# A change to a kernel

A Trainium2 kernel in Tile for eight cores. Each change is traced through the code before it is run; then its result is given, and at the end why.

## The inputs

From the reference program:

~~~python
D_MODEL = 1024
BATCH = 1
SEQ = 256
DEPTH = 2
D_MIX = D_MODEL
GLA_HEADS = 4
GLA_DV = D_MIX // 2 // GLA_HEADS
GLA_DK = GLA_DV // 2
GLA_RANK = 16
GLA_GATE_NORM = 16.0
HG_HEADS = 4
HG_DK = 128
HG_DV = D_MIX // 2 // HG_HEADS
CHUNK = 64
D_FF_DENSE = 2816
N_EXPERTS = 8
TOP_K = 2
D_FF_EXPERT = 3584
PLE_DIM = 256
EPS = 1e-6
HEAD_EPS = 1e-5
F_MIN = 1e-6
GLA_QK = GLA_HEADS * GLA_DK
GLA_V = GLA_HEADS * GLA_DV
HG_K = HG_HEADS * HG_DK
HG_V = HG_HEADS * HG_DV
IN_SPLIT_SIZES = (GLA_QK, GLA_QK, GLA_V, GLA_V, GLA_RANK, GLA_RANK,
                  HG_K, HG_K, HG_K, HG_V, HG_V)
D_IN_PROJ = sum(IN_SPLIT_SIZES)
kernel_name = "hybrid_gla_hgrn2_moe_bidir_encoder"
_drawn_inputs = setup_float32
def setup_float32(seed: int = 0) -> dict:
    key = jax.random.key(0)
    ks = jax.random.split(key, 24)
    f32 = jnp.float32
    def nrm(k, shape, fan_in):
        return jax.random.normal(k, shape, f32) * (fan_in ** -0.5)
    def gain(k, shape):
        return 1.0 + 0.05 * jax.random.normal(k, shape, f32)
    n_dense = (DEPTH + 1) // 2
    n_moe = DEPTH // 2
    return {
        "x": jax.random.normal(ks[0], (BATCH, SEQ, D_MODEL), f32),
        "p": jax.random.normal(ks[1], (DEPTH, BATCH, SEQ, PLE_DIM), f32),
        "w_in": nrm(ks[2], (DEPTH, D_MODEL, D_IN_PROJ), D_MODEL),
        "gla_wg2": nrm(ks[3], (DEPTH, 2, GLA_RANK, GLA_QK), GLA_RANK),
        "gla_bg": 0.1 * jax.random.normal(ks[4], (DEPTH, 2, GLA_QK), f32),
        "hg_lb_logits": jax.random.normal(ks[5], (DEPTH, 2, HG_K), f32),
        "gla_onorm": gain(ks[6], (DEPTH, GLA_DV)),
        "hg_onorm": gain(ks[7], (DEPTH, HG_DV)),
        "w_out": nrm(ks[8], (DEPTH, D_MIX, D_MODEL), D_MIX),
        "norm_mix": gain(ks[9], (DEPTH, D_MODEL)),
        "norm_ffn": gain(ks[10], (DEPTH, D_MODEL)),
        "w_dense_gate": nrm(ks[11], (n_dense, D_MODEL, D_FF_DENSE), D_MODEL),
        "w_dense_up": nrm(ks[12], (n_dense, D_MODEL, D_FF_DENSE), D_MODEL),
        "w_dense_down": nrm(ks[13], (n_dense, D_FF_DENSE, D_MODEL), D_FF_DENSE),
        "w_router": nrm(ks[14], (n_moe, D_MODEL, N_EXPERTS), D_MODEL),
        "w_exp_gate": nrm(ks[15], (n_moe, N_EXPERTS, D_MODEL, D_FF_EXPERT), D_MODEL),
        "w_exp_up": nrm(ks[16], (n_moe, N_EXPERTS, D_MODEL, D_FF_EXPERT), D_MODEL),
        "w_exp_down": nrm(ks[17], (n_moe, N_EXPERTS, D_FF_EXPERT, D_MODEL), D_FF_EXPERT),
        "w_ple_proj": nrm(ks[18], (DEPTH, PLE_DIM, D_MODEL), PLE_DIM),
        "w_ple_gate": nrm(ks[19], (DEPTH, D_MODEL, D_MODEL), D_MODEL),
        "norm_ple": gain(ks[20], (DEPTH, D_MODEL)),
        "norm_final": gain(ks[21], (D_MODEL,)),
    }
def setup_float32(seed=0):
    import zlib
    import numpy as np
    out = dict(_drawn_inputs(seed))
    spreads = {}
    factors = {}
    for name, (base, spread) in spreads.items():
        noise = np.random.default_rng([zlib.crc32(name.encode()), seed]).standard_normal(out[name].shape)
        drawn = base * np.exp(spread * noise) if base else spread * noise
        out[name] = __import__('jax').numpy.asarray(drawn.astype(out[name].dtype))
    for name, factor in factors.items():
        out[name] = (out[name] * factor).astype(out[name].dtype)
    return out
def setup_inputs():
    return {k: jnp.asarray(v).astype(jnp.bfloat16) for k, v in setup_float32(0).items()}
~~~

## The kernel

This version passes the check below. Parts that the changes do not touch are left out, as marked.

~~~python
import numpy as np
import concourse.bass as bass
from concourse import mybir
BF = mybir.dt.bfloat16
F32 = mybir.dt.float32
AF = mybir.ActivationFunctionType
ALU = mybir.AluOpType
EX = ("core_a", "core_b", "hbm")
GROUPS = [list(range(8))]
D = 1024
HALVES = (64, 32, 16, 8, 4)
def input_shard_spec():
# ... lines 13 to 18 left out
        "w_exp_down": (None, EX, None, None),
    }
def _decay_consts():
    T = 256
    s = np.arange(T)[:, None]
    t = np.arange(T)[None, :]
    def level(h):
        a = (t // (2 * h)) * 2 * h
        up = t >= a + h
        return np.where(up, (s >= a + h) & (s <= t), (s > t) & (s <= a + h - 1)).astype(np.float32)
    def pair(h):
# ... lines 30 to 45 stand in the diff
        cols += [on]
        out.append(np.concatenate(cols, axis=1))
    return np.stack(out)
def kernel(tc, ins, outs):
    import ml_dtypes
# ... lines 51 to 58 stand in the diff
    iotc = nc.inline_tensor(np.tile(np.arange(128, dtype=np.float32), (128, 1)), name="iota_const")
    selc = nc.inline_tensor(np.repeat(np.eye(8, dtype=np.float32)[:, None, :], 128, axis=1).copy(), name="sel_const")
    pid = nc.sync.partition_id()
    head = pid // 2
    dirn = pid % 2
    with (
        tc.sbuf_pool(name="keep", bufs=1) as keep,
        tc.sbuf_pool(name="wts", bufs=1) as wp,
        tc.sbuf_pool(name="exps", bufs=3) as ep,
        tc.sbuf_pool(name="work", bufs=1) as wk,
        tc.sbuf_pool(name="work2", bufs=1) as wk2,
        tc.psum_pool(name="ps", bufs=1) as pp,
    ):
        nc.scalar.preload_act_table_set("natural_log_exp_and_others")
        gates = []
        def dma(out, in_):
            d = nc.sync.dma_start(out=out, in_=in_)
            if gates:
                g = gates.pop()
                tc.add_manual_dep(
                    d.ins, g.ins.name, mybir.DependencyInfo(mybir.DependencyClass.Sync, mybir.DependencyReason.DATA), reason="weights after the exchange"
                )
            return d
# ... lines 82 to 96 stand in the diff
        def load_win(l):
# ... lines 98 to 117 stand in the diff
            src = ins[name][l].rearrange("(k p) c -> p k c", p=128)
            for i in range(4):
                dma(out=w[:, 2 * i : 2 * i + 2, :], in_=src[:, 2 * i : 2 * i + 2, :])
            return w
        def load_ple(l):
            pj = wp.tile([128, 2, 1024], BF, name="wplp", tag="wplp")
            dma(out=pj[:], in_=ins["w_ple_proj"][l].rearrange("(k p) c -> p k c", p=128))
            return load_square("w_ple_gate", l, "wple"), pj
        idn = keep.tile([128, 128], BF, name="idn")
        sdma(out=idn[:], in_=eye[:, :])
        rows = keep.tile([128, 128], BF, name="rows")
        nc.vector.memset(rows[:], 0.0)
        r0 = 0
        for nm in ("norm_mix", "norm_ffn", "norm_ple"):
            sdma(out=rows[r0 : r0 + 16, :], in_=ins[nm][:, :].rearrange("l (k c) -> (l k) c", c=128))
            r0 += 16
        sdma(out=rows[48:56, :], in_=ins["norm_final"][:].rearrange("(k c) -> k c", c=128))
        sdma(out=rows[56:58, :], in_=ins["gla_onorm"][:, :])
        sdma(out=rows[58:60, :], in_=ins["hg_onorm"][:, :])
# ... lines 137 to 145 stand in the diff
        lbcols = keep.tile([2, 128], BF, name="lbcols")
        lsrc = ins["hg_lb_logits"][:, bass.ds(dirn, 1), bass.ds(head * 128, 128)]
        dma(out=lbcols[:], in_=lsrc.rearrange("l o c -> (l o) c"))
        dma(out=lbrows[:], in_=lsrc.rearrange("l o c -> o l c"))
        sel = keep.tile([128, 8], F32, name="sel")
        dma(out=sel[:], in_=selc[bass.ds(pid, 1)].rearrange("o p e -> (o p) e"))
        wr = keep.tile([128, 8, 8], BF, name="wr")
        dma(out=wr[:], in_=ins["w_router"][0].rearrange("(k p) e -> p k e", p=128))
        tri = keep.tile([128, 128], BF, name="tri")
        dma(out=tri[:], in_=tric[:, :])
        iot = keep.tile([128, 128], F32, name="iot")
        dma(out=iot[:], in_=iotc[:, :])
        wdg = wp.tile([128, 8, 352], BF, name="wdg")
        dma(out=wdg[:], in_=ins["w_dense_gate"][0].rearrange("(k p) f -> p k f", p=128))
        wdu = wp.tile([128, 8, 352], BF, name="wdu")
        dma(out=wdu[:], in_=ins["w_dense_up"][0].rearrange("(k p) f -> p k f", p=128))
        wdd = wp.tile([128, 3, 1024], BF, name="wdd")
        dma(out=wdd[:, 0:2, :], in_=ins["w_dense_down"][0, 0:256, :].rearrange("(k p) c -> p k c", p=128))
        dma(out=wdd[0:96, 2, :], in_=ins["w_dense_down"][0, 256:352, :])
# ... lines 165 to 176 left out
        vecs = keep.tile([128, 128], F32, name="vecs")
# ... lines 178 to 182 left out
        def rstd_of(ps, eps, dst, scale=1.0):
# ... lines 184 to 194 left out
        uT = wk.tile([128, 8, 256], BF, name="uT", tag="t4b")
# ... lines 196 to 218 left out
        lbc = keep.tile([128, 4], F32, name="lbc")
# ... lines 220 to 228 left out
        pt = one()
        nc.tensor.matmul(pt[:, 0:256], ones[0:1, :], lbrows[:].rearrange("p a b -> p (a b)"), start=True, stop=True)
        lbt = keep.tile([128, 4, 128], F32, name="lbt")
        nc.vector.tensor_copy(lbt[:, 0:2, :].rearrange("p a b -> p (a b)"), pt[:, 0:256])
        nc.vector.tensor_tensor(lbt[:, 0, :], lbt[:, 0, :], lbt[:, 1, :], ALU.subtract)
        nc.vector.tensor_scalar(lbt[:, 0, :], lbt[:, 0, :], 40.0, -40.0, ALU.min, ALU.max)
        nc.scalar.activation(lbt[:, 1, :], lbt[:, 0, :], AF.Exp)
        nc.vector.tensor_scalar(lbt[:, 2, :], lbt[:, 1, :], 1.0, None, ALU.add)
        nc.vector.reciprocal(lbt[:, 2, :], lbt[:, 2, :])
        nc.vector.tensor_tensor(lbt[:, 3, :], lbt[:, 1, :], lbt[:, 2, :], ALU.mult)
        def local_norm(wvec, dst):
            sq = wk2.tile([128, 8, 32], BF, name="sq")
            nc.vector.tensor_tensor(sq[:], hres[:], hres[:], ALU.mult)
            p = one()
            for k in range(8):
                nc.tensor.matmul(p[:, 0:32], onesd[:], sq[:, k, :], start=k == 0, stop=k == 7)
            rr = wk2.tile([128, 32], F32, name="rr")
            rstd_of(p[:, 0:32], epsD[:], rr[:])
            hw = wk2.tile([128, 8, 32], F32, name="hw")
# ... lines 248 to 367 stand in the diff
            nc.vector.tensor_tensor(osq[:], of, of, ALU.mult)
            pn = one()
# ... lines 370 to 376 stand in the diff
            for m in range(8):
                for c in range(8):
                    mm(pm[:, 32 * m : 32 * m + 32], wout[:, c, 128 * m : 128 * m + 128], y[:, c % 4, c // 4, :], start=c == 0, stop=c == 7)
# ... lines 380 to 386 stand in the diff
                    mm(pr[:, 32 * m : 32 * m + 32], pj[:, c, 128 * m : 128 * m + 128], pT[:, l, c, :], start=c == 0, stop=c == 1)
            prs = wk2.tile([128, 256], F32, name="prs", tag="osum")
            nc.scalar.copy(prs[:], pr[:, 0:256])
            local_norm(nple(l), u3[:])
            pg = one()
            for m in range(8):
                for c in range(8):
                    mm(pg[:, 32 * m : 32 * m + 32], w[:, c, 128 * m : 128 * m + 128], u3[:, c, :], start=c == 0, stop=c == 7)
            gz = wk2.tile([128, 256], F32, name="gz")
            nc.vector.tensor_scalar(gz[:], pg[:, 0:256], -44.0, None, ALU.max)
            nc.scalar.activation(gz[:], gz[:], AF.Exp, scale=-1.0)
            nc.scalar.activation(gz[:], gz[:], AF.Ln, bias=1.0)
            nc.scalar.activation(gz[:], gz[:], AF.Exp, scale=-1.0)
            nc.vector.tensor_tensor(gz[:], gz[:], prs[:], ALU.mult)
            nc.vector.tensor_tensor(hf, hf, gz[:], ALU.add)
        arrived = {}
        def gather(dst, src, name, pat="R p f -> S p R f"):
            cc.remote_dma_broadcast_einops(dst, src, remote_sem=sem[name], repeat=pat)
            cc.wait_inc(sem[name], 16, acquire=[dst])
        def glu(dst, pg, n, parts):
            zg = wk2.tile([128, 256], F32, name="zg", bufs=2)
            eg = wk2.tile([128, 256], F32, name="eg", bufs=2)
            P = slice(0, parts)
            nc.vector.tensor_scalar(zg[P, 0:n], pg[P, 0, :], -44.0, None, ALU.max)
            nc.scalar.activation(eg[P, 0:n], zg[P, 0:n], AF.Exp, scale=-1.0)
            nc.scalar.activation(eg[P, 0:n], eg[P, 0:n], AF.Ln, bias=1.0)
            nc.scalar.activation(eg[P, 0:n], eg[P, 0:n], AF.Exp, scale=-1.0)
            nc.vector.tensor_tensor(zg[P, 0:n], zg[P, 0:n], pg[P, 1, :], ALU.mult)
            nc.vector.tensor_tensor(dst, zg[P, 0:n], eg[P, 0:n], ALU.mult)
        def fold_partials(l, part):
            cc.remote_dma_broadcast_einops(recv_p[l][:].rearrange("p r a b -> p r (a b)"), part, remote_sem=sem["p%d" % l], rearrange="R p S f -> S p R f")
            cc.wait_inc(sem["p%d" % l], 16, acquire=[recv_p[l][:]])
            p = one()
# ... lines 420 to 432 stand in the diff
            rall = lambda t: t[:].rearrange("p r a b -> p r (a b)")
            mixer(0, lambda k, j=None: uT[:, k, :] if j is None else uT[:, k, 128 * j : 128 * j + 128], *win0, wout0)
            gates.append(arrived["o0"])
            ple0 = load_ple(0)
            v = wk2.tile([128, 8, 32], BF, name="v")
            local_norm(nffn(0), v[:])
            gather(rall(recv_v[0]), flat(v[:]), "v0")
            hid = wk.tile([128, 3, 256], BF, name="hid")
            for f in range(3):
                n = 128 if f < 2 else 96
                pg = one()[:].rearrange("p (a b) -> p a b", a=2)
                for i, w in enumerate((wdg, wdu)):
                    for k in range(8):
                        mi = nc.tensor.matmul(pg[0:n, i, :], w[:, k, 128 * f : 128 * f + n], recv_v[0][:, :, k, :], start=k == 0, stop=k == 7)
                        if f == 0 and i == 0 and k == 0:
                            gates.append(mi)
                            win1 = load_win(1)
# ... lines 450 to 456 stand in the diff
                        n = 128 if f < 2 else 96
                        nc.tensor.matmul(pd[:, 256 * i : 256 * i + 256], wdd[0:n, f, 128 * m : 128 * m + 128], hid[0:n, f, :], start=f == 0, stop=f == 2)
                srcp = pd[:, 0:512].rearrange("p (m s t) -> p s m t", m=2, t=32)
                dstp = part[:, :, 2 * mp : 2 * mp + 2, :]
                if mp % 2:
                    nc.vector.tensor_copy(dstp, srcp)
                else:
                    nc.scalar.copy(dstp, srcp)
            fold_partials(0, rall(part))
            gates.append(arrived["p0"])
            wout1 = load_square("w_out", 1, "wout")
            ple(0, *ple0)
            u1 = wk2.tile([128, 8, 32], BF, name="u1")
            local_norm(vecs[:, 8:16], u1[:])
            gather(recv_u[:], u1[:], "u", "R p k t -> S p k R t")
# ... lines 472 to 502 stand in the diff
            nc.vector.tensor_copy(lg[:].rearrange("p a b -> p (a b)"), prt[:, 0:16])
            vtok = wk.tile([128, 2, 1024], BF, name="vtok", tag="t4a")
            for j in range(2):
                pv = bigE()
                for k in range(8):
                    nc.tensor.matmul(pv[:, 128 * k : 128 * k + 128], vT(k, j), idn[:], start=True, stop=True)
                nc.scalar.copy(vtok[:, j, :], pv[:])
            mx = wk.tile([128, 2, 8], F32, name="mx")
            sc = wk.tile([128, 5, 2], F32, name="sc")
            ex = wk.tile([128, 2, 2, 8], F32, name="ex")
            for j in range(2):
                nc.vector.max(mx[:, j, :], lg[:, j, :])
            b28 = [128, 2, 8]
            nc.vector.tensor_tensor(ex[:, 0], lg[:], mx[:, :, 0:1].to_broadcast(b28), ALU.subtract)
            nc.vector.tensor_tensor(sc[:, 0, :], mx[:, :, 1], mx[:, :, 0], ALU.subtract)
            nc.scalar.activation(ex[:, 0], ex[:, 0], AF.Exp)
            nc.scalar.activation(sc[:, 1, :], sc[:, 0, :], AF.Exp)
            nc.vector.tensor_tensor(ex[:, 1], lg[:], mx[:, :, 1:2].to_broadcast(b28), ALU.is_ge)
            nc.vector.tensor_tensor(ex[:, 1], ex[:, 1], sel[:].unsqueeze(1).to_broadcast(b28), ALU.mult)
            mown = sc[:, 2, :]
# ... lines 523 to 529 stand in the diff
            nc.tensor.matmul(ppos[:, 2:3], ones[:], mbf[:, 0:1], start=True, stop=False)
            nc.tensor.matmul(ppos[:, 2:3], ones[:], mbf[:, 1:2], start=False, stop=True)
            pos = wk.tile([128, 4], F32, name="pos")
            nc.vector.tensor_copy(pos[:, 0:3], ppos[:, 0:3])
            cnt = wk.tile([128, 1], mybir.dt.int32, name="cnt")
            nc.vector.tensor_copy(cnt[:], pos[:, 2:3])
            gow = sc[:, 3, :]
            nc.vector.tensor_tensor(ex[:, 0], ex[:, 0], ex[:, 1], ALU.mult)
            nc.vector.reduce_sum(gow, ex[:, 0], axis=mybir.AxisListType.X)
            nc.vector.tensor_scalar(sc[:, 1, :], sc[:, 1, :], 1.0, None, ALU.add)
            nc.vector.reciprocal(sc[:, 4, :], sc[:, 1, :])
            nc.vector.tensor_tensor(gow, gow, sc[:, 4, :], ALU.mult)
            part = wk.tile([128, 8, 8, 32], BF, name="part", tag="t4c")
            def expert_pass(i0, get_unit):
                mm = nc.tensor.matmul
                if i0:
                    nc.vector.tensor_scalar(pos[:, 0:2], pos[:, 0:2], float(-i0), None, ALU.add)
                st = wk.tile([128, 2, 128], BF, name="st")
                sgt = wk.tile([128, 2, 128], BF, name="sgt")
                for j in range(2):
                    nc.vector.tensor_scalar(st[:, j, :], iot[:], pos[:, j : j + 1], mown[:, j : j + 1], ALU.is_equal, ALU.mult)
                vg = wk.tile([128, 8, 128], BF, name="vg", tag="t2a")
                pv = bigE()
                for k in range(8):
                    for j in range(2):
                        mm(pv[:, 128 * k : 128 * k + 128], vtok[:, j, 128 * k : 128 * k + 128], st[:, j, :], start=j == 0, stop=j == 1)
                nc.scalar.copy(vg[:, 0:4, :].rearrange("p a b -> p (a b)"), pv[:, 0:512])
# ... lines 557 to 563 stand in the diff
                nc.scalar.copy(gt[:], pg[:, 0:256])
                yp = bigE()
                def down(fp, he, ed_):
                    for f in range(2):
                        for n in range(2):
                            mm(yp[:, 512 * n : 512 * n + 512], he[:, 128 * f : 128 * f + 128], ed_[:, f, 512 * n : 512 * n + 512], start=fp == 0 and f == 0, stop=fp == 13 and f == 1)
                late = None
                for fp in range(14):
                    eg_, eu_, ed_ = get_unit(fp)
                    pgu = one()[:].rearrange("p (a b) -> p a b", a=2)
                    for i, w in enumerate((eg_, eu_)):
                        for f in range(2):
                            for k in range(8):
                                mm(pgu[:, i, 128 * f : 128 * f + 128], w[:, k, 128 * f : 128 * f + 128], vg[:, k, :], start=k == 0, stop=k == 7)
                    he = wk2.tile([128, 256], BF, name="he", bufs=2)
                    glu(he[:], pgu, 256, 128)
                    if late:
                        down(*late)
                    late = (fp, he, ed_)
                down(*late)
                ys = wk.tile([128, 1024], BF, name="ys", tag="t4b")
# ... lines 585 to 591 stand in the diff
                    srcp = pd[:, 0:512].rearrange("p (m s t) -> p s m t", m=2, t=32)
                    dstp = part[:, :, 2 * mp : 2 * mp + 2, :]
                    if i0:
                        nc.vector.tensor_tensor(dstp, dstp, srcp, ALU.add)
                    elif mp % 2:
                        nc.vector.tensor_copy(dstp, srcp)
# ... lines 598 to 603 stand in the diff
            local_norm(nfin, fin[:])
            pf = one()
            for k in range(8):
                q = k // 2
# ... lines 608 to 613 stand in the diff
~~~

## The check

Each version is built for the chip and then run in the instruction-level simulator with its race detector on. The run must end, and the outputs must be finite and agree with the reference within bounds. A version can fail by a data race, a semaphore race, a deadlock, NaN or inf, wrong values, a read of memory that it has not written, or a refusal by the build. The simulator fills memory that was never written with NaN and refuses most reads of bytes that still belong to an earlier tile. Tile gives a tile its slot at its first write; tiles of one tag take their slots in the order in which the code first writes them, while other ready work may be reordered; a deadlock over slots is found when the kernel is built.

## Change 1, to the kernel above

~~~diff
--- before.py
+++ after.py
@@ -30,16 +30,17 @@
         return ((s // (2 * h) == t // (2 * h)) & (s % (2 * h) < h) & (t % (2 * h) >= h)).astype(np.float32)
     r = (t // 4) * 4 + 1
     diag = ((s > r) & (s <= t)).astype(np.float32) - ((s > t) & (s <= r)).astype(np.float32)
-    w = [diag] + [level(h) for h in HALVES] + [-diag]
-    m = [((s // 4 == t // 4) & (s <= t)).astype(np.float32)] + [pair(h) for h in HALVES]
+    lv = [level(h) for h in HALVES]
+    m = [pair(h) for h in HALVES] + [((s // 4 == t // 4) & (s <= t)).astype(np.float32)]
     cross = level(128)
     out = []
     for d in range(2):
         f = (lambda a: a) if d == 0 else (lambda a: a[::-1, ::-1])
-        cols = [f(a)[:128, :128] for a in w]
-        c = f(cross)
-        cols += [c[:128, :128], c[128:, 128:]]
-        cols += [f(a)[:128, :128] for a in m]
+        lo = lambda a: f(a)[:128, :128]
+        hi = lambda a: f(a)[128:, 128:]
+        cols = [lo(-diag), lo(cross)] + [lo(a) for a in lv] + [lo(diag)]
+        cols += [lo(-diag), hi(cross), lo(lv[0]), lo(lv[1])]
+        cols += [lo(a) for a in m]
         on = np.ones((128, 128), np.float32)
         on[:, 0] = d == 0
         on[:, 1] = d == 1
@@ -51,8 +52,8 @@
     nc = tc.nc
     out = outs[0]
     bf = ml_dtypes.bfloat16
-    NPL = 16
-    NPRE = 3
+    NPL = 19
+    OVERFLOW = False
     dcon = nc.inline_tensor(_decay_consts().astype(bf), name="decay_consts")
     eye = nc.inline_tensor(np.eye(128, dtype=np.float32).astype(bf), name="eye_const")
     tric = nc.inline_tensor(np.triu(np.ones((128, 128), np.float32), 1).astype(bf), name="tri_const")
@@ -82,15 +83,13 @@
         sdma = nc.scalar.dma_start
         def bigE():
             return pp.tile([128, 1024], F32, name="E", tag="E", bufs=2)
-        def bigS():
-            return pp.tile([128, 1024], F32, name="S", tag="S", bufs=1)
         def one():
-            return pp.tile([128, 512], F32, name="s1", tag="s1", bufs=2)
+            return pp.tile([128, 512], F32, name="b", tag="b", bufs=4)
         recv_o = [keep.tile([128, 8, 3, 32], BF, name=f"recv_o{l}") for l in range(2)]
         recv_v = [keep.tile([128, 8, 8, 32], BF, name=f"recv_v{l}") for l in range(2)]
         recv_p = [keep.tile([128, 8, 8, 32], BF, name=f"recv_p{l}") for l in range(2)]
         recv_u = keep.tile([128, 8, 8, 32], BF, name="recv_u")
-        recv_f = keep.tile([128, 8, 256], BF, name="recv_f")
+        recv_f = recv_u[:].rearrange("p k r t -> p k (r t)")
         xt = wk.tile([128, 2, 1024], BF, name="xt", tag="t4a")
         for j in range(2):
             dma(out=xt[:, j, :], in_=ins["x"][0, 128 * j : 128 * j + 128, :])
@@ -98,20 +97,20 @@
             w = wp.tile([128, 8, 784], BF, name="win", tag="win")
             src = ins["w_in"][l].rearrange("(k p) c -> p k c", p=128)
             segs = [
-                (384, 64, 256 + head * 64),
-                (448, 16, 1536 + dirn * 16),
-                (256, 128, 2080 + head * 128 + dirn * 512),
-                (464, 64, head * 64),
-                (528, 128, 1568 + head * 128),
-                (128, 128, 512 + head * 128),
-                (0, 128, 3104 + head * 128),
+                (0, 16, 1536 + dirn * 16),
+                (16, 64, 256 + head * 64),
+                (80, 64, head * 64),
+                (144, 128, 2080 + head * 128 + dirn * 512),
+                (272, 128, 1568 + head * 128),
+                (400, 128, 512 + head * 128),
+                (528, 128, 3104 + head * 128),
                 (656, 128, 1024 + head * 128 + dirn * 2592),
             ]
             for o, n, c in segs:
                 dma(out=w[:, :, o : o + n], in_=src[:, :, bass.ds(c, n)])
             g2 = wp.tile([128, 64], BF, name="wg2", tag="wg2")
-            dma(out=g2[64:80, :], in_=ins["gla_wg2"][l, bass.ds(dirn, 1), :, bass.ds(head * 64, 64)].rearrange("o r c -> (o r) c"))
-            dma(out=g2[80:81, :], in_=ins["gla_bg"][l, bass.ds(dirn, 1), bass.ds(head * 64, 64)])
+            dma(out=g2[0:16, :], in_=ins["gla_wg2"][l, bass.ds(dirn, 1), :, bass.ds(head * 64, 64)].rearrange("o r c -> (o r) c"))
+            dma(out=g2[16:17, :], in_=ins["gla_bg"][l, bass.ds(dirn, 1), bass.ds(head * 64, 64)])
             return w, g2
         def load_square(name, l, tag):
             w = wp.tile([128, 8, 1024], BF, name=tag, tag=tag)
@@ -137,9 +136,9 @@
         win0 = load_win(0)
         dc = keep.tile([128, NPL, 128], BF, name="dc")
         dma(out=dc[:], in_=dcon[bass.ds(dirn, 1)].rearrange("o s (a t) -> (o s) a t", t=128))
-        xown = wk.tile([32, 1024], BF, name="xown")
+        xown = wk.tile([32, 1024], BF, name="xown", tag="z")
         dma(out=xown[:], in_=ins["x"][0, bass.ds(pid * 32, 32), :])
-        pown = wk.tile([32, 2, 256], BF, name="pown")
+        pown = wk.tile([32, 2, 256], BF, name="pown", tag="e")
         dma(out=pown[:], in_=ins["p"][:, 0, bass.ds(pid * 32, 32), :].rearrange("l t c -> t l c"))
         wout0 = load_square("w_out", 0, "wout")
         lbrows = keep.tile([1, 2, 128], BF, name="lbrows")
@@ -248,120 +247,156 @@
             nc.gpsimd.tensor_tensor(hw[:], hres[:], wvec.unsqueeze(2).to_broadcast([128, 8, 32]), ALU.mult)
             nc.vector.tensor_tensor(dst, hw[:], rr[:].unsqueeze(1).to_broadcast([128, 8, 32]), ALU.mult)
         def mixer(l, u, win, g2, wout, first_mm=None):
-            b1 = bigE()
-            b2 = bigE()
-            b3 = bigS()
             mm = nc.tensor.matmul
-            tok = [b2[:, 512:896], b3[:, 0:384]]
+            as3 = lambda a: a.rearrange("p (s t) -> p s t", t=32)
+            send = wk2.tile([128, 8, 3, 32], BF, name="send")
+            pa = one()
+            for k in range(8):
+                mi = mm(pa[0:16, 0:256], win[:, k, 0:16], u(k), start=k == 0, stop=k == 7)
+                if first_mm and k == 0:
+                    first_mm(mi)
+            ph = one()
             for j in range(2):
                 for k in range(8):
-                    mi = mm(tok[j], u(k, j), win[:, k, 0:384], start=k == 0, stop=k == 7)
-                    if first_mm and j == 0 and k == 0:
-                        first_mm(mi)
-            fm = [(b1[0:80, 0:256], 384, 464), (b1[0:64, 256:512], 464, 528), (b1[:, 512:768], 528, 656), (b1[:, 768:1024], 656, 784), (b2[:, 0:256], 256, 384)]
-            for o, c0, c1 in fm:
+                    mm(ph[:, 128 * j : 128 * j + 128], u(k, j), win[:, k, 144:272], start=k == 0, stop=k == 7)
+            glr = wk2.tile([32, 256], BF, name="glr")
+            nc.vector.memset(glr[:], 1.0)
+            nc.vector.tensor_copy(glr[0:16, :], pa[0:16, 0:256])
+            for j in range(2):
+                mm(pa[:, 256 + 64 * j : 320 + 64 * j], glr[0:17, 128 * j : 128 * j + 128], g2[0:17, :], start=True, stop=True)
+            ga = pa[:, 256:384]
+            pk = one()
+            for c, w0, sw in ((0, 16, 0), (128, 16, 1), (256, 80, 0)):
                 for k in range(8):
-                    mm(o, win[:, k, c0:c1], u(k), start=k == 0, stop=k == 7)
-            gk = wk2.tile([128, 256], BF, name="gk")
-            nc.vector.memset(gk[64:96, :], 1.0)
-            nc.vector.tensor_copy(gk[0:80, :], b1[0:80, 0:256])
-            gq = wk2.tile([64, 256], BF, name="gq")
-            nc.scalar.activation(gq[:], b1[0:64, 256:512], AF.Copy, scale=0.125)
-            ga = b2[:, 256:384]
-            for j in range(2):
-                mm(ga[:, 64 * j : 64 * j + 64], gk[64:81, 128 * j : 128 * j + 128], g2[64:81, :], start=True, stop=True)
-            vv = wk2.tile([128, 2, 256], BF, name="vv")
-            for j in range(2):
-                nc.scalar.copy(vv[:, j, :], tok[j][:, 0:256])
+                    for j in range(2):
+                        mm(pk[64 * j : 64 * j + 64, c : c + 128], win[:, k, w0 : w0 + 64], u(k, 1 - j if sw else j), start=k == 0, stop=k == 7, tile_position=(0, 64 * j))
+            gm = wk2.tile([128, 3, 128], F32, name="gm")
+            nc.scalar.activation(gm[:, 1, :], ga, AF.Abs)
+            nc.vector.tensor_scalar(gm[:, 0, :], ga, -460.0, 0.0, ALU.max, ALU.min)
+            nc.scalar.activation(gm[:, 1, :], gm[:, 1, :], AF.Exp, scale=-1.0)
+            nc.scalar.activation(gm[:, 2, :], gm[:, 1, :], AF.Ln, bias=1.0)
+            gg = wk2.tile([128, 2, 64], BF, name="gg")
+            nc.vector.tensor_tensor(gg[:].rearrange("p a b -> p (a b)"), gm[:, 0, :], gm[:, 2, :], ALU.subtract)
             z = wk.tile([128, 1024], F32, name="z")
-            for j in range(2):
-                nc.vector.tensor_scalar(z[:, 768 + 128 * j : 896 + 128 * j], tok[j][:, 256:384], -44.0, None, ALU.max)
-            nc.vector.tensor_scalar(z[:, 0:512], b1[:, 512:1024], -44.0, None, ALU.max)
-            nc.vector.tensor_scalar(z[:, 512:768], b2[:, 0:256], -44.0, None, ALU.max)
             e = wk.tile([128, 1024], F32, name="e")
             sg = wk.tile([128, 1024], F32, name="sg")
-            ln = sg
             gh = wk2.tile([128, 2, 128], BF, name="gh")
             ghf = gh[:].rearrange("p a b -> p (a b)")
             t4 = slice(768, 1024)
+            nc.vector.tensor_scalar(z[:, t4], ph[:, 0:256], -44.0, None, ALU.max)
             nc.scalar.activation(e[:, t4], z[:, t4], AF.Exp, scale=-1.0)
-            nc.scalar.activation(ln[:, t4], e[:, t4], AF.Ln, bias=1.0)
+            nc.scalar.activation(sg[:, t4], e[:, t4], AF.Ln, bias=1.0)
             if l == 0:
-                nc.vector.tensor_scalar(ghf, ln[:, t4], -1.0, float(np.log(1e-6)), ALU.mult, ALU.max)
+                nc.vector.tensor_scalar(ghf, sg[:, t4], -1.0, float(np.log(1e-6)), ALU.mult, ALU.max)
             else:
-                nc.scalar.activation(sg[:, t4], ln[:, t4], AF.Exp, scale=-1.0)
+                nc.scalar.activation(sg[:, t4], sg[:, t4], AF.Exp, scale=-1.0)
                 s3 = sg[:, t4].rearrange("p (a b) -> p a b", a=2)
                 nc.vector.tensor_tensor(s3, s3, lbt[:, 3:4, :].to_broadcast([128, 2, 128]), ALU.mult)
                 nc.vector.tensor_tensor(s3, s3, lbt[:, 2:3, :].to_broadcast([128, 2, 128]), ALU.add)
                 nc.vector.tensor_scalar(sg[:, t4], sg[:, t4], 1e-6, None, ALU.max)
                 nc.scalar.activation(ghf, sg[:, t4], AF.Ln)
-            gm = wk2.tile([128, 3, 128], F32, name="gm")
-            nc.vector.tensor_scalar(gm[:, 0, :], ga, -460.0, 0.0, ALU.max, ALU.min)
-            nc.scalar.activation(gm[:, 1, :], ga, AF.Abs)
-            nc.scalar.activation(gm[:, 1, :], gm[:, 1, :], AF.Exp, scale=-1.0)
-            nc.scalar.activation(gm[:, 2, :], gm[:, 1, :], AF.Ln, bias=1.0)
-            gg = wk2.tile([128, 2, 64], BF, name="gg")
-            nc.vector.tensor_tensor(gg[:].rearrange("p a b -> p (a b)"), gm[:, 0, :], gm[:, 2, :], ALU.subtract)
-            t3 = slice(0, 768)
-            nc.scalar.activation(e[:, t3], z[:, t3], AF.Exp, scale=-1.0)
-            nc.scalar.activation(ln[:, t3], e[:, t3], AF.Ln, bias=1.0)
-            nc.scalar.activation(sg[:, t3], ln[:, t3], AF.Exp, scale=-1.0)
+            gkq = wk2.tile([128, 3, 128], BF, name="gkq")
+            nc.vector.tensor_copy(gkq[:, 0:2, :].rearrange("p a b -> p (a b)"), pk[:, 0:256])
+            nc.scalar.activation(gkq[:, 2, :], pk[:, 256:384], AF.Copy, scale=0.125)
+            pf = one()
+            for o, c0 in ((0, 144), (256, 272)):
+                for k in range(8):
+                    mm(pf[:, o : o + 256], win[:, k, c0 : c0 + 128], u(k), start=k == 0, stop=k == 7)
             hq = wk2.tile([128, 256], BF, name="hq")
             hk = wk2.tile([128, 256], BF, name="hk")
-            send = wk2.tile([128, 8, 3, 32], BF, name="send")
-            nc.vector.scalar_tensor_tensor(hq[:], z[:, 0:256], 128.0**-0.5, sg[:, 0:256], ALU.mult, ALU.mult)
-            omlb = 1.0 if l == 0 else lbc[:, 3:4]
-            nc.vector.scalar_tensor_tensor(hk[:], e[:, 512:768], omlb, sg[:, 512:768], ALU.mult, ALU.mult)
-            as3 = lambda a: a.rearrange("p (s t) -> p s t", t=32)
-            nc.gpsimd.tensor_tensor(send[:, :, 2, :], as3(z[:, 256:512]), as3(sg[:, 256:512]), ALU.mult)
-            for kind in range(2):
-                dk = 64 if kind == 0 else 128
-                g = gg if kind == 0 else gh
-                q = gq if kind == 0 else hq
-                kk = gk if kind == 0 else hk
-                vo = 128 if kind == 0 else 0
-                qt = wk2.tile([128, 2, 7, 128], BF, name="qt")
-                kt = wk2.tile([128, 2, 7, 128], BF, name="kt")
+            t2 = slice(0, 512)
+            nc.vector.tensor_scalar(z[:, t2], pf[:], -44.0, None, ALU.max)
+            nc.scalar.activation(e[:, t2], z[:, t2], AF.Exp, scale=-1.0)
+            nc.scalar.activation(sg[:, t2], e[:, t2], AF.Ln, bias=1.0)
+            nc.scalar.activation(sg[:, t2], sg[:, t2], AF.Exp, scale=-1.0)
+            def exps(pe, out, lw, j, n, pos):
+                mm(pe[:, 0:512], lw, dc[:, 0:4, :] if j == 0 else dc[:, 8:12, :], start=True, stop=True, **pos)
+                mm(pe[:, 512:1024], lw, dc[:, 4:8, :], start=True, stop=True, **pos)
+            pe = bigE()
+            for j in range(2):
+                exps(pe[64 * j : 64 * j + 64, :], None, gg[:, j, :], j, 64, dict(tile_position=(0, 64 * j)))
+            for j in range(2):
+                mm(pa[64 * j : 64 * j + 64, 384:512], gg[:, 1 - j, :], dc[:, 9 if j == 0 else 1, :], start=True, stop=True, tile_position=(0, 64 * j))
+            ee = wk2.tile([128, 8, 128], BF, name="ee", bufs=3)
+            nc.scalar.activation(ee[:].rearrange("p a b -> p (a b)"), pe[:], AF.Exp, scale=1.0 / 16)
+            ex = wk2.tile([128, 128], BF, name="ex")
+            nc.scalar.activation(ex[:], pa[:, 384:512], AF.Exp, scale=1.0 / 16)
+            qt = wk2.tile([128, 1, 7, 128], BF, name="qt")
+            kt = wk2.tile([128, 1, 7, 128], BF, name="kt")
+            b7 = [128, 7, 128]
+            nc.vector.tensor_tensor(qt[:, 0], ee[:, 1:8, :], gkq[:, 2:3, :].to_broadcast(b7), ALU.mult)
+            nc.vector.tensor_tensor(kt[:, 0], ee[:, 0:7, :], gkq[:, 0:1, :].to_broadcast(b7), ALU.mult)
+            nc.vector.tensor_tensor(kt[:, 0, 1, :], ex[:], gkq[:, 1, :], ALU.mult)
+            pv = one()
+            for j in range(2):
+                for k in range(8):
+                    mm(pv[:, 256 * j : 256 * j + 256], u(k, j), win[:, k, 400:656], start=k == 0, stop=k == 7)
+            vv = wk2.tile([128, 2, 256], BF, name="vv")
+            nc.scalar.copy(vv[:].rearrange("p a b -> p (a b)"), pv[:])
+            def attend(kind, kk, qq):
+                vo = 128 * kind
+                px = one()
                 for j in range(2):
-                    pe = bigE()
-                    pe3 = pe[0:dk, :]
-                    lw = g[:, j, :]
-                    mm(pe3[:, 0:512], lw, dc[:, 0:4, :], start=True, stop=True)
-                    mm(pe3[:, 512:768], lw, dc[:, 4:6, :], start=True, stop=True)
-                    mm(pe3[:, 768:896], lw, dc[:, 7 + j, :], start=True, stop=True)
-                    mm(pe3[:, 896:1024], lw, dc[:, 6, :], start=True, stop=True)
-                    ee = wk2.tile([128, 8, 128], BF, name="ee", bufs=2)
-                    nc.scalar.activation(ee[0:dk].rearrange("p a b -> p (a b)"), pe3, AF.Exp, scale=1.0 / 16 if kind == 0 else 1.0)
-                    sl = slice(128 * j, 128 * j + 128)
-                    nc.vector.tensor_tensor(qt[0:dk, j], ee[0:dk, 0:7, :], q[0:dk, sl].unsqueeze(1).to_broadcast([dk, 7, 128]), ALU.mult)
-                    nc.vector.tensor_tensor(kt[0:dk, j], ee[0:dk, 1:8, :], kk[0:dk, sl].unsqueeze(1).to_broadcast([dk, 7, 128]), ALU.mult)
-                po = one()
-                px = one()
+                    mm(px[:, 128 * j : 128 * j + 128], kk(j, 1, True), qq(j, 0), start=True, stop=True)
                 sx = wk2.tile([128, 2, 128], BF, name="sx")
-                for j in range(2):
-                    mm(px[:, 128 * j : 128 * j + 128], kt[0:dk, 1 - j, 5, :], qt[0:dk, j, 6, :], start=True, stop=True)
                 nc.scalar.activation(sx[:, 0, :], px[:, 0:128], AF.Copy, scale=bwdcol)
                 nc.scalar.activation(sx[:, 1, :], px[:, 128:256], AF.Copy, scale=fwdcol)
+                sm = wk2.tile([128, 2, 6, 128], BF, name="sm")
+                pl = [(2, 1), (3, 2), (4, 3), (5, 4), (6, 5), (0, 6)]
+                p2 = one()
                 for j in range(2):
-                    psc = bigS()
-                    for i in range(6):
-                        mm(psc[:, 128 * i : 128 * i + 128], kt[0:dk, j, 6 if i == 0 else i - 1, :], qt[0:dk, j, i, :], start=True, stop=True)
-                    sm = wk2.tile([128, 6, 128], BF, name="sm", bufs=2)
-                    nc.vector.tensor_tensor(sm[:], psc[:, 0:768].rearrange("p (a b) -> p a b", b=128), dc[:, 9:15, :], ALU.mult)
-                    o = po[:, 128 * j : 128 * j + 128]
+                    p1 = one()
+                    for i in range(4):
+                        mm(p1[:, 128 * i : 128 * i + 128], kk(j, pl[i][0]), qq(j, pl[i][1]), start=True, stop=True)
+                    nc.vector.tensor_tensor(sm[:, j, 0:4, :], p1[:].rearrange("p (a b) -> p a b", b=128), dc[:, 12:16, :], ALU.mult)
+                    for i in range(2):
+                        c = 256 * j + 128 * i
+                        mm(p2[:, c : c + 128], kk(j, pl[4 + i][0]), qq(j, pl[4 + i][1]), start=True, stop=True)
+                nc.vector.tensor_tensor(sm[:, :, 4:6, :], p2[:].rearrange("p (j a b) -> p j a b", j=2, b=128), dc[:, 16:18, :].unsqueeze(1).to_broadcast([128, 2, 2, 128]), ALU.mult)
+                po = px
+                for j in range(2):
+                    o = po[:, 256 + 128 * j : 384 + 128 * j]
                     mm(o, vv[:, 1 - j, vo : vo + 128], sx[:, j, :], start=True, stop=False)
                     for i in range(6):
-                        mm(o, vv[:, j, vo : vo + 128], sm[:, i, :], start=False, stop=i == 5)
-                nc.scalar.copy(send[:, :, kind, :], as3(po[:, 0:256]))
+                        mm(o, vv[:, j, vo : vo + 128], sm[:, j, i, :], start=False, stop=i == 5)
+                nc.scalar.copy(send[:, :, kind, :], as3(po[:, 256:512]))
+            qt2 = wk2.tile([128, 2, 7, 128], BF, name="qt2")
+            kt2 = wk2.tile([128, 2, 7, 128], BF, name="kt2")
+            ehg = []
+            for j in range(2):
+                pe = bigE()
+                exps(pe[:], None, gh[:, j, :], j, 128, {})
+                ee = wk2.tile([128, 8, 128], BF, name="ee", bufs=3)
+                nc.scalar.activation(ee[:].rearrange("p a b -> p (a b)"), pe[:], AF.Exp)
+                ehg.append(ee)
+            omlb = 1.0 if l == 0 else lbc[:, 3:4]
+            nc.vector.scalar_tensor_tensor(hk[:], e[:, 0:256], omlb, sg[:, 0:256], ALU.mult, ALU.mult)
+            nc.vector.scalar_tensor_tensor(hq[:], z[:, 256:512], 128.0**-0.5, sg[:, 256:512], ALU.mult, ALU.mult)
+            attend(
+                0,
+                lambda j, i, x=False: kt[64 * j : 64 * j + 64, 0, i, :],
+                lambda j, i: qt[64 * j : 64 * j + 64, 0, i, :],
+            )
+            for j in range(2):
+                sl = slice(128 * j, 128 * j + 128)
+                nc.vector.tensor_tensor(qt2[:, j], ehg[j][:, 1:8, :], hq[:, sl].unsqueeze(1).to_broadcast(b7), ALU.mult)
+                nc.vector.tensor_tensor(kt2[:, j], ehg[j][:, 0:7, :], hk[:, sl].unsqueeze(1).to_broadcast(b7), ALU.mult)
+            pr = one()
+            for k in range(8):
+                mm(pr[:, 0:256], win[:, k, 656:784], u(k), start=k == 0, stop=k == 7)
+            t1 = slice(512, 768)
+            nc.vector.tensor_scalar(z[:, t1], pr[:, 0:256], -44.0, None, ALU.max)
+            nc.scalar.activation(e[:, t1], z[:, t1], AF.Exp, scale=-1.0)
+            nc.scalar.activation(sg[:, t1], e[:, t1], AF.Ln, bias=1.0)
+            nc.scalar.activation(sg[:, t1], sg[:, t1], AF.Exp, scale=-1.0)
+            nc.vector.scalar_tensor_tensor(send[:, :, 2, :], as3(z[:, t1]), wrow[l][:], as3(sg[:, t1]), ALU.mult, ALU.mult)
+            attend(1, lambda j, i, x=False: kt2[:, 1 - j if x else j, i, :], lambda j, i: qt2[:, j, i, :])
             cc.remote_dma_broadcast_einops(
                 recv_o[l][:].rearrange("p r a b -> p r (a b)"), send[:].rearrange("p r a b -> p r (a b)"), remote_sem=sem["o%d" % l], rearrange="R p S f -> S p R f"
             )
             cc.wait_inc(sem["o%d" % l], 16, acquire=[recv_o[l][:]])
             rv = recv_o[l][:].rearrange("p (h d) k t -> p h d k t", d=2)
             o = wk2.tile([128, 4, 2, 32], F32, name="osum")
-            rw = wk2.tile([128, 4, 2, 32], F32, name="rw")
-            for kind in range(2):
-                nc.gpsimd.tensor_scalar(rw[:, :, kind, :], rv[:, :, kind, 2, :], vecs[:, 56 + 2 * kind + l : 57 + 2 * kind + l], None, ALU.mult)
             arrived["o%d" % l] = nc.vector.tensor_tensor(o[:], rv[:, :, 0, 0:2, :], rv[:, :, 1, 0:2, :], ALU.add)
             osq = wk2.tile([128, 256], BF, name="osq")
             of = o[:].rearrange("p a b t -> p (a b t)")
@@ -370,7 +405,8 @@
             mm(pn[:, 0:256], onesv[:], osq[:], start=True, stop=True)
             rr = wk2.tile([128, 256], F32, name="rr2")
             rstd_of(pn[:, 0:256], epsH[:], rr[:])
-            nc.vector.tensor_tensor(of, of, rw[:].rearrange("p a b t -> p (a b t)"), ALU.mult)
+            for kind in range(2):
+                nc.vector.tensor_tensor(o[:, :, kind, :], o[:, :, kind, :], rv[:, :, kind, 2, :], ALU.mult)
             y = wk2.tile([128, 4, 2, 32], BF, name="y")
             nc.vector.tensor_tensor(y[:].rearrange("p a b t -> p (a b t)"), of, rr[:], ALU.mult)
             pm = one()
@@ -380,7 +416,7 @@
             nc.vector.tensor_tensor(hf, hf, pm[:, 0:256], ALU.add)
         def ple(l, w, pj):
             u3 = wk2.tile([128, 8, 32], BF, name="u3")
-            pr = bigS()
+            pr = one()
             mm = nc.tensor.matmul
             for m in range(8):
                 for c in range(2):
@@ -420,13 +456,17 @@
             for r in range(8):
                 arrived["p%d" % l] = nc.tensor.matmul(p[:, 0:256], idn[:], recv_p[l][:, r].rearrange("p a b -> p (a b)"), start=r == 0, stop=r == 7)
             nc.vector.tensor_tensor(hf, hf, p[:, 0:256], ALU.add)
+        wrow = [keep.tile([128, 1], F32, name=f"wrow{l}") for l in range(2)]
         fwdcol = keep.tile([128, 1], F32, name="fwdcol")[:]
         bwdcol = keep.tile([128, 1], F32, name="bwdcol")[:]
-        nc.vector.tensor_copy(fwdcol, dc[:, 15, 0:1])
-        nc.vector.tensor_copy(bwdcol, dc[:, 15, 1:2])
+        nc.vector.tensor_copy(fwdcol, dc[:, 18, 0:1])
+        nc.vector.tensor_copy(bwdcol, dc[:, 18, 1:2])
+        for l in range(2):
+            nc.vector.tensor_tensor(wrow[l][:], vecs[:, 56 + l : 57 + l], fwdcol, ALU.mult)
+            nc.vector.scalar_tensor_tensor(wrow[l][:], vecs[:, 58 + l : 59 + l], bwdcol, wrow[l][:], ALU.mult, ALU.add)
         names = ["o0", "v0", "p0", "u", "o1", "v1", "p1", "f"]
-        shared = [recv_o[0][:], recv_o[1][:], recv_v[0][:], recv_v[1][:], recv_p[0][:], recv_p[1][:], recv_u[:], recv_f[:]]
-        with tc.collective(replica_groups=GROUPS, shared_outs=shared, sems=8) as cc:
+        shared = [recv_o[0][:], recv_o[1][:], recv_v[0][:], recv_v[1][:], recv_p[0][:], recv_p[1][:], recv_u[:]]
+        with tc.manual_schedule(engines={mybir.EngineType.SP}), tc.collective(replica_groups=GROUPS, shared_outs=shared, sems=8) as cc:
             sem = dict(zip(names, cc.sems))
             flat = lambda a: a.rearrange("p a b -> p (a b)")
             flat2 = lambda a: a.rearrange("p a b -> p (a b)")
@@ -450,7 +490,7 @@
                 glu(hid[0:n, f, :], pg, 256, n)
             part = wk.tile([128, 8, 8, 32], BF, name="part", tag="t4c")
             for mp in range(4):
-                pd = bigS() if mp % 2 else bigE()
+                pd = one()
                 for i in range(2):
                     m = 2 * mp + i
                     for f in range(3):
@@ -472,31 +512,38 @@
             wge = ins["w_exp_gate"][0, 0].rearrange("(k p) f -> p k f", p=128)
             wue = ins["w_exp_up"][0, 0].rearrange("(k p) f -> p k f", p=128)
             wde = ins["w_exp_down"][0, 0].rearrange("(f p) c -> p f c", p=128)
-            def load_unit(fp):
-                eg_ = ep.tile([128, 8, 256], BF, name="weg")
-                dma(out=eg_[:], in_=wge[:, :, 256 * fp : 256 * fp + 256])
-                eu_ = ep.tile([128, 8, 256], BF, name="weu")
-                dma(out=eu_[:], in_=wue[:, :, 256 * fp : 256 * fp + 256])
-                ed_ = ep.tile([128, 2, 1024], BF, name="wed")
-                dma(out=ed_[:], in_=wde[:, 2 * fp : 2 * fp + 2, :])
+            def load_unit(fp, pool=None, tag=None):
+                if tag == "dense":
+                    t = [wp.tile([128, 2048], BF, name="u" + x, tag=x)[:] for x in ("wdg", "wdu", "wdd")]
+                else:
+                    whole = (pool or ep).tile([128, 3, 2048], BF, name="unit", tag=tag or "unit")
+                    t = [whole[:, i, :] for i in range(3)]
+                eg_ = t[0].rearrange("p (k c) -> p k c", c=256)
+                eu_ = t[1].rearrange("p (k c) -> p k c", c=256)
+                ed_ = t[2].rearrange("p (k c) -> p k c", c=1024)
+                dma(out=eg_, in_=wge[:, :, 256 * fp : 256 * fp + 256])
+                dma(out=eu_, in_=wue[:, :, 256 * fp : 256 * fp + 256])
+                dma(out=ed_, in_=wde[:, 2 * fp : 2 * fp + 2, :])
                 return eg_, eu_, ed_
             units = []
             def first_mm(mi):
                 gates.append(mi)
-                for fp in range(NPRE):
-                    units.append(load_unit(fp))
+                units.extend([load_unit(0), load_unit(1), load_unit(2), load_unit(3, tag="dense")])
             mixer(1, lambda k, j=None: flat2(recv_u[:, k]) if j is None else flat2(recv_u[:, k])[:, 128 * j : 128 * j + 128], *win1, wout1, first_mm)
+            gates.append(arrived["o1"])
+            units.extend([load_unit(4, wp, "wple"), load_unit(5, wp, "win")])
             v = wk2.tile([128, 8, 32], BF, name="v")
             local_norm(nffn(1), v[:])
             gather(recv_v[1][:], v[:], "v1", "R p k t -> S p k R t")
             vT = lambda k, j: flat2(recv_v[1][:, k])[:, 128 * j : 128 * j + 128]
-            prt = bigS()
+            prt = one()
             for j in range(2):
                 for k in range(8):
                     mi = nc.tensor.matmul(prt[:, 8 * j : 8 * j + 8], vT(k, j), wr[:, k, :], start=k == 0, stop=k == 7)
                     if j == 0 and k == 0:
                         gates.append(mi)
-            for fp in range(NPRE, 14):
+            units.append(load_unit(6, wp, "wout"))
+            for fp in range(7, 14):
                 units.append(load_unit(fp))
             ple1 = load_ple(1)
             lg = wk.tile([128, 2, 8], F32, name="lg")
@@ -523,7 +570,7 @@
             nc.vector.reduce_sum(mown, ex[:, 1], axis=mybir.AxisListType.X)
             mbf = wk.tile([128, 2], BF, name="mbf")
             nc.vector.tensor_copy(mbf[:], mown)
-            ppos = bigS()
+            ppos = one()
             nc.tensor.matmul(ppos[:, 0:1], tri[:], mbf[:, 0:1], start=True, stop=True)
             nc.tensor.matmul(ppos[:, 1:2], tri[:], mbf[:, 1:2], start=True, stop=False)
             nc.tensor.matmul(ppos[:, 1:2], ones[:], mbf[:, 0:1], start=False, stop=True)
@@ -557,7 +604,7 @@
                 nc.vector.tensor_copy(vg[:, 4:8, :].rearrange("p a b -> p (a b)"), pv[:, 512:1024])
                 for j in range(2):
                     nc.vector.tensor_scalar(sgt[:, j, :], st[:, j, :], gow[:, j : j + 1], None, ALU.mult)
-                pg = bigS()
+                pg = one()
                 for j in range(2):
                     mm(pg[:, 128 * j : 128 * j + 128], sgt[:, j, :], idn[:], start=True, stop=True)
                 gt = wk.tile([128, 256], BF, name="gt")
@@ -585,7 +632,7 @@
                 nc.scalar.copy(ys[:, 0:512], yp[:, 0:512])
                 nc.vector.tensor_copy(ys[:, 512:1024], yp[:, 512:1024])
                 for mp in range(4):
-                    pd = bigS() if mp % 2 else bigE()
+                    pd = one()
                     for i in range(2):
                         m = 2 * mp + i
                         mm(pd[:, 256 * i : 256 * i + 256], ys[:, 128 * m : 128 * m + 128], gt[:], start=True, stop=True)
@@ -598,6 +645,10 @@
                     else:
                         nc.scalar.copy(dstp, srcp)
             expert_pass(0, lambda fp: units[fp])
+            if OVERFLOW:
+                many = nc.values_load(cnt[0:1, 0:1], min_val=0, max_val=256)
+                with tc.If(many > 128):
+                    expert_pass(128, load_unit)
             fold_partials(1, rall(part))
             ple(1, *ple1)
             fin = wk2.tile([128, 8, 32], BF, name="fin")
@@ -608,6 +659,6 @@
                 nc.tensor.matmul(pf[32 * q : 32 * q + 32, 128 * (k % 2) : 128 * (k % 2) + 128], fin[:, k, :], idn[:], start=True, stop=True, tile_position=(0, 32 * q))
             fo = wk2.tile([128, 256], BF, name="fo")
             nc.vector.tensor_copy(fo[:], pf[:, 0:256])
-            gather(recv_f[:], fo[:], "f")
+            gather(recv_f, fo[:], "f")
         for q in range(4):
             dma(out=out[0, :, 256 * q : 256 * q + 256].rearrange("(r t) c -> t r c", t=32), in_=recv_f[32 * q : 32 * q + 32])
~~~

### Trace

1. Hunks in order.
- Constants: `dc` grows from 16 to 19 planes and is reordered; `NPRE` goes, `OVERFLOW = False` comes.
- PSUM: tag "S" goes; `one()` becomes tag "b" with 4 buffers; "E" keeps 2. `recv_f` becomes a view of `recv_u`.
- `load_win`: `win` columns are permuted; `wg2` moves to partitions 0:17.
- `xown` and `pown` take tags "z" and "e".
- `mixer`: rewritten. GLA uses both 64-partition halves, with new tiles `glr`, `gkq`, `ex`, `qt2`, `kt2`; `ee` gets 3 buffers; `attend` is new.
- Output norm: `rw` goes and `wrow` scales the gate on the sender.
- Collective: `recv_f` leaves `shared`; SP gets a manual schedule.
- Experts: units use one tile, and units 3 to 6 use old weight slots.
- PSUM users of `bigS` move to `one()`; the final gather goes to `recv_f`.

2. Are planes and indices consistent? Planes: 0 is -diag, 1 is cross low, 2..6 are the levels, 7 is diag, 8 is -diag, 9 is cross high, 10 and 11 are the first two levels, 12..16 are pair masks, 17 is the diagonal mask, 18 is `on`. That is 19, matching `NPL = 19`. `exps` fills `ee` 0..3 from 0:4 or 8:12, and 4..7 from 4:8. `qt` takes `ee[:, 1:8]` (0 cross, 1..5 levels, 6 diag); `kt` takes `ee[:, 0:7]` (0 -diag, 1 cross, 2..6 levels). `pl` begins `(2, 1)`, both level 64, and ends `(0, 6)`, -diag with diag. Masks 12:16 then 16:18 follow that order. `fwdcol` reads plane 18. The indices agree.

3. Do the new `win` columns match their readers? 0:16 is the gate rank, 16:80 GLA k, 80:144 GLA q, 144:272 HGRN f, 272:400 HGRN q, 400:528 GLA v, 528:656 HGRN v, 656:784 output gate. `pk` reads 16, 16 swapped, 80. `pf` puts f in z[0:256], q in z[256:512]; `hk` uses the former and `hq` the latter. `vo = 128 * kind` selects GLA v at 0. `glr` rows 0:16 hold the rank and row 16 holds 1.0 from the memset, against the bias in `g2[16:17]`. For the GLA cross term, half j holds `gg[:, 1 - j, :]` with plane 9 at j=0 and plane 1 at j=1, times swapped k in `gkq[:, 1, :]`. This is the other token block, as the old `kt[..., 1 - j, 5, :]` was. These close.

4. Is PSUM capacity or slot order a deadlock? "E" takes 2 x 2 banks and "b" 4 x 1, which is 8 banks of 2 KiB. In the projections the first writes are `pa`, `ph`, `pk`, `pf`, then `pv`; `pv` needs a free slot, and the last reader of each of the four, for `pa` the `ex` activation, is earlier in code. In `attend` the first writes are `px`, `p1` (j=0), `p2`, `p1` (j=1), so four slots are enough. The release of `px` needs the later `p1` and `p2` tiles, but these four tiles fit the four slots.

5. Accumulation groups: can one start flag lose another's sum? `pk` interleaves j inside k, but j=0 writes partitions 0:64 and j=1 writes 64:128. The Trainium skill's PSUM page clears written-bits per bank and 32-partition quadrant, so the two groups are independent. `po` runs j=0 to its stop before j=1 starts. `pf` and `pv` run group after group. No loss.

6. Now which array rows do `attend`'s matmuls use? For kind 0 the operands are `kt[64 * j : 64 * j + 64, 0, i, :]` and `qt[64 * j : 64 * j + 64, 0, i, :]`. At j=0 the contraction is on partitions 0:64, at j=1 on 64:128. The skill's TensorE page takes the row position from the operands' start partition, so these are row tiles 0 and 64, each with 128 output columns.

7. Where do those matmuls write? `mm(px[:, 128 * j : 128 * j + 128], kk(j, 1, True), qq(j, 0), start=True, stop=True)`:
- j=0: row tile 0, `px` bytes 0:512 of each partition, all four quadrants.
- j=1: row tile 64, bytes 512:1024 of the same 2 KiB bank, all four quadrants.

The two are adjacent on the PE queue. `tile_position` is absent, but the operand starts fix the rows.

8. Does anything order them? No semaphore wait stands between; both are TensorE instructions, and their columns are disjoint, so there is no data dependency either. Tile gives two TensorE instructions queue order only, and row tiles are its named exception to bank safety. The PSUM page says that different row tiles may not access one bank at the same time, and that two such writes raise `PSUM_COLLISION` at four or more fp32 columns; here each has 128. Matmuls on distinct row groups run concurrently, about 4 ns apart. In-order completion does not stop the overlap. This is a bank conflict.

9. Could a K=128 matmul separate them? At `px` none stands between j=0 and j=1. `p2` has the same shape: j=0 writes columns 0:256 from row tile 0 and j=1 writes 256:512 from row tile 64, with only j=1's four `p1` matmuls between, also on row tile 64. `p1` itself is a new tile per j and is clean. For kind 1, `kt2` and `qt2` span 128 partitions, so no row tiling occurs. The removed code kept each kind's operands at partition 0, with K of 64 or 128, and so had one row position there.

10. Do other tiled matmuls conflict? `pk`, the `gg` exponent matmuls and the cross matmul into `pa[..., 384:512]` use K=128 with column tiles 0 and 64. Different column tiles may share a bank on disjoint partitions. Clean.

11. Is `recv_f` over `recv_u` a race? A peer sends "f" only after its `fold_partials(1)`, which waits on "p1" from every core. Each core's "p1" follows "v1" and so its own "o1", whose `send` depends on all matmuls reading `recv_u`. The later write is ordered after those reads.

12. Are unit slots sound? `wple` and `wout` hold 16384 bytes and `win` 12544, against a unit's 12288. `wdg`, `wdu` hold 5632 and `wdd` 6144, against 4096. On SP the order is units 0..3, 4, 5, 6, 7..13, then `load_ple(1)`; unit 7 waits for unit 0's consumption, and `expert_pass` consumes in index order. `load_ple(1)` waits only for unit 4. No cycle appears. `xown` and `pown` are read in lines left out, so their tag sharing cannot be traced further.

13. Is the gate scaling equal? `rv[:, :, kind, 2, :]` comes from the core with `dirn == kind`; `wrow` adds the GLA gain times `fwdcol` and the HGRN gain times `bwdcol`. The same factor reaches the same data. `OVERFLOW` is False and the earlier code had no second pass either.

14. Weighing: indices, slots, ordering across cores and unit loads close. The fault found is in the first mixer's GLA `attend`: two unsynchronised writes from row tiles 0 and 64 into the bank of `px`, and again into `p2`. It is met on every schedule that keeps PE order, before any output. The remaining doubt is whether the race detector reports this pairing. The forecast is a PSUM bank conflict.

Verdict before the run: it fails with a data race (chance of passing: 20 in 100).

### Result

The version failed with a data race.

~~~text
concourse.bass_interp.WorkerRaceCondition: Worker process crashed during simulation: 1 (exit code 1), 2 (exit code 1), 3 (exit code 1), 4 (exit code 1), 5 (exit code 1), 6 (exit code 1), 7 (exit code 1), 8 (exit code 1)
Worker 1 raised bass_rust.PsumBankConflict: PSUM bank conflict (core 0): PE WRITE(b_454) and the earlier PE WRITE(b_454) both use PSUM bank 2, partitions 0-31, and nothing orders them: the earlier instruction is PE instruction #296 and engine PE is only synchronized with PE instructions through #254. PSUM collision: two Tensor Engine matmuls from different row tiles (stationary operands at SBUF partitions 0 and 64, tiling mode 64x128) write the same PSUM bank quadrant (partitions 0-127 and 0-127) without ordering. The PE array runs different row tiles of one tiling mode concurrently; on trn2 t [cut]
Prior Instruction I-455 :  PE Matmult out=[dt.float32@b_454_set:[[512, 128], [1, 128]]] in=[dt.bfloat16@qt_416_set:[[896, 64], [1, 128]], dt.bfloat16@kt_417_set+128:[[896, 64], [1, 128]]] start_tensor_calc=True stop_tensor_calc=True tile_size=(64, 128) tile_position=(0, 0) ldweights=False  layer=timed_kernel
Current Instruction I-456 :  PE Matmult out=[dt.float32@b_454_set+128:[[512, 128], [1, 128]]] in=[dt.bfloat16@qt_416_set+57344:[[896, 64], [1, 128]], dt.bfloat16@kt_417_set+57472:[[896, 64], [1, 128]]] start_tensor_calc=True stop_tensor_calc=True tile_size=(64, 128) tile_position=(64, 0) ldweights=False  update:S[PE_88]+=2 layer=timed_kernel
Prior Instruction Traceback:
File "kernel.py", line 474, in kernel
mixer(0, lambda k, j=None: uT[:, k, :] if j is None else uT[:, k, 128 * j : 128 * j + 128], *win0, wout0)
File "kernel.py", line 375, in mixer
attend(
File "kernel.py", line 340, in attend
mm(px[:, 128 * j : 128 * j + 128], kk(j, 1, True), qq(j, 0), start=True
~~~

## Trying a fix

Steps 7 and 8 found it: I-455 (`kt`, `qt` at partition 0, the prior instruction) and I-456 (partition 64, the current one) write columns 0 and 128 of `px`, tile `b_454`, bank 2. Step 9 names `p2` too. For these writes, each row tile can be given its own bank.

~~~diff
--- before.py
+++ after.py
@@ -336,13 +336,12 @@
             def attend(kind, kk, qq):
                 vo = 128 * kind
-                px = one()
+                px = [one(), one()]
                 for j in range(2):
-                    mm(px[:, 128 * j : 128 * j + 128], kk(j, 1, True), qq(j, 0), start=True, stop=True)
+                    mm(px[j][:, 0:128], kk(j, 1, True), qq(j, 0), start=True, stop=True)
                 sx = wk2.tile([128, 2, 128], BF, name="sx")
-                nc.scalar.activation(sx[:, 0, :], px[:, 0:128], AF.Copy, scale=bwdcol)
-                nc.scalar.activation(sx[:, 1, :], px[:, 128:256], AF.Copy, scale=fwdcol)
+                nc.scalar.activation(sx[:, 0, :], px[0][:, 0:128], AF.Copy, scale=bwdcol)
+                nc.scalar.activation(sx[:, 1, :], px[1][:, 0:128], AF.Copy, scale=fwdcol)
                 sm = wk2.tile([128, 2, 6, 128], BF, name="sm")
                 pl = [(2, 1), (3, 2), (4, 3), (5, 4), (6, 5), (0, 6)]
-                p2 = one()
                 for j in range(2):
                     p1 = one()
@@ -351,14 +350,13 @@
                     nc.vector.tensor_tensor(sm[:, j, 0:4, :], p1[:].rearrange("p (a b) -> p a b", b=128), dc[:, 12:16, :], ALU.mult)
                     for i in range(2):
-                        c = 256 * j + 128 * i
-                        mm(p2[:, c : c + 128], kk(j, pl[4 + i][0]), qq(j, pl[4 + i][1]), start=True, stop=True)
-                nc.vector.tensor_tensor(sm[:, :, 4:6, :], p2[:].rearrange("p (j a b) -> p j a b", j=2, b=128), dc[:, 16:18, :].unsqueeze(1).to_broadcast([128, 2, 2, 128]), ALU.mult)
-                po = px
+                        c = 128 + 128 * i
+                        mm(px[j][:, c : c + 128], kk(j, pl[4 + i][0]), qq(j, pl[4 + i][1]), start=True, stop=True)
+                    nc.vector.tensor_tensor(sm[:, j, 4:6, :], px[j][:, 128:384].rearrange("p (a b) -> p a b", b=128), dc[:, 16:18, :], ALU.mult)
                 for j in range(2):
-                    o = po[:, 256 + 128 * j : 384 + 128 * j]
+                    o = px[j][:, 384:512]
                     mm(o, vv[:, 1 - j, vo : vo + 128], sx[:, j, :], start=True, stop=False)
                     for i in range(6):
                         mm(o, vv[:, j, vo : vo + 128], sm[:, j, i, :], start=False, stop=i == 5)
-                nc.scalar.copy(send[:, :, kind, :], as3(po[:, 256:512]))
+                    nc.scalar.copy(send[:, 4 * j : 4 * j + 4, kind, :], as3(o))
             qt2 = wk2.tile([128, 2, 7, 128], BF, name="qt2")
             kt2 = wk2.tile([128, 2, 7, 128], BF, name="kt2")
~~~

`px[0]` takes GLA writes from row tile 0 only, `px[1]` from row tile 64 only. Each holds the cross block, two score blocks and the output: 512 columns, one bank. With two `p1` tiles `attend` still needs four "b" slots, so no slot cycle is added. Each output group opens after its score blocks are masked and closes alone. The remaining risk is a later fault in the large change that the first error hid. Chance of passing: 77 in 100.

The patched version passed the check.

The run confirms that separate banks per j close the conflict; the patched version was not run on a chip. It cures the fault and keeps the packed GLA halves. One masked multiply and one `send` copy become two each. The `p2` split was not tested alone. The forecast's "from row tile 64 only" is false: the output matmuls into `px[1]` contract over all 128 partitions. Only the cross and score writes are so confined.

## Why change 1 failed

The deciding rule is in the message and in the Trainium skill's PSUM page: different row tiles may not write one bank quadrant at the same time, disjoint columns or not. Before the change each kind's operands started at partition 0 for both j, so one row position served both. On trn2 the page measured `PSUM_COLLISION` (error 1004) for such writes at four or more fp32 columns; these have 128.

The trace in hindsight. The forecast before the first run was right. Steps 6 to 8 decided it, and the result settles the doubt in step 14, whether the detector reports this pairing. Step 1's "units use one tile" does not hold for unit 3, which `load_unit` places in three tiles, under `wdg`, `wdu` and `wdd`. Step 12's "`load_ple(1)` waits only for unit 4" is false too. `load_ple` first allocates `wplp`, whose earlier tile `ple(0, *ple0)` reads, so its `pj` load waits for that reader too; unit 4 holds only the `wple` slot. The shared `p2` of step 9, likely a second conflict, is gone from the patched version and was never reported by itself.

To carry over. When a change packs matmuls into different row tiles, such as K=64 on partitions 0-63 and 64-127, check that no two row tiles of one tiling mode write one PSUM bank and quadrant without a wait or an explicit drain between them. A PSUM tile for each row tile is enough; disjoint columns of one bank and PE queue order are not.
